# A change to a kernel

A Trainium2 kernel in raw Bass. Each change is traced through the code before it is run; then its result is given, and at the end why.

## The inputs

From the reference program:

~~~python
D_MODEL = 1024
BATCH = 1
SEQ = 256
DEPTH = 1
CHUNK = 64
HEAD_DIM = 64
N_HEADS_SB = 4
N_HEADS_CH = 8
CONV_CH = 256
CONV_WIDTH = 3
N_PREV_CHUNKS = 8
BAND = (N_PREV_CHUNKS + 1) * CHUNK
REL_CLIP = 128
Q_BLOCK = 128
D_SB = N_HEADS_SB * HEAD_DIM
D_CH = N_HEADS_CH * HEAD_DIM
D_MIX = D_SB + D_CH + CONV_CH
D_IN = 3 * D_SB + 3 * D_CH + 3 * CONV_CH
N_OUT_GROUPS = D_MIX // HEAD_DIM
D_FF = ((8 * D_MODEL // 3 + 255) // 256) * 256
EPS = 1e-6
GMLP_WIDTH = 768
GMLP_GROUPS = 4
GMLP_GROUP_DIM = GMLP_WIDTH // GMLP_GROUPS
GMLP_CHUNK = 128
HEADS_PER_GROUP = 4
DILATED_GROUPS = ((128, 1), (512, 4), (2048, 16))
N_ATTN_GROUPS = 3
N_ATTN_HEADS = N_ATTN_GROUPS * HEADS_PER_GROUP
ATTN_WIDTH = N_ATTN_HEADS * HEAD_DIM
ATTN_OUT_WIDTH = HEADS_PER_GROUP * HEAD_DIM
ATTN_BLOCK = 128
ROPE_THETA = 500000.0
ROT_DIM = HEAD_DIM // 4
N_BRANCHES = 2
IN_WIDTH = 2 * GMLP_WIDTH + 3 * ATTN_WIDTH + N_BRANCHES * D_MODEL
D_FF_2 = 2816
_drawn_inputs = setup_inputs
def setup_inputs(seed=0):
    out = dict(first_inputs(seed))
    for name, value in second_inputs(seed + 1).items():
        if name != "x":
            out[name + "_2"] = value
    return out
def setup_inputs(seed=0):
    import zlib
    import numpy as np
    out = dict(_drawn_inputs(seed))
    spreads = {}
    factors = {'q_norm_w': 4.219,
     'k_norm_w': 5.337,
     'out_norm_w': 3.388,
     'ffn_norm_w': 4.665,
     'mix_norm_g_2': 7.198,
     'gmlp_norm_g_2': 27.676,
     'ffn_norm_g_2': 16.537,
     'conv_b_2': 47.222,
     'final_norm_g_2': 8.111,
     'b_spatial_2': 3.419}
    for name, (base, spread) in spreads.items():
        noise = np.random.default_rng([zlib.crc32(name.encode()), seed]).standard_normal(out[name].shape)
        drawn = base * np.exp(spread * noise) if base else spread * noise
        out[name] = __import__('jax').numpy.asarray(drawn.astype(out[name].dtype))
    for name, factor in factors.items():
        out[name] = (out[name] * factor).astype(out[name].dtype)
    return out
~~~

## The kernel

This version passes the check below. Parts that the changes do not touch are left out, as marked.

~~~python
from contextlib import ExitStack
import numpy as np
import concourse.bass as bass
from concourse import mybir
F32 = mybir.dt.float32
F32R = mybir.dt.float32r
I32 = mybir.dt.int32
ALU = mybir.AluOpType
ACT = mybir.ActivationFunctionType
AX = mybir.AxisListType
P = 128
T = 256
TT = T // P
D = 1024
KT = D // P
HD = 64
EPS = 1e-6
NEG = -1e30
UNIT = 16 * P
HALF = UNIT // 2
UF = 256
WIDE = 512
WARM_UP = 14
RING = 3
D_SB, D_CH, D_CV = 256, 512, 256
H_SB, H_CH = D_SB // HD, D_CH // HD
D_FF = 2816
FF_STEPS = D_FF // UF
GMLP = 768
# ... lines 30 to 39 left out
OUT1 = (1, 3, 2, 0)
# ... lines 41 to 47 stand in the diff
FF_K = D_FF // P
U_IN1 = 0
U_OUT1 = U_IN1 + len(IN1)
U_FF1 = U_OUT1 + KT // 2
U_DOWN1 = U_FF1 + 2 * FF_STEPS
U_IN2 = U_DOWN1 + FF_STEPS
U_WB = U_IN2 + len(IN2)
U_WA = U_WB + 1
U_OUT2 = U_WA + GMLP // P // 2
U_FF2 = U_OUT2 + KT // 2
U_DOWN2 = U_FF2 + 2 * FF_STEPS
# ... lines 59 to 61 left out
def end2(name):
    return max(n for n, job in enumerate(IN2) if job[0] == name)
COLS = {}
_at = 0
for _name, _n in (("attn_norm", KT), ("out_norm", KT), ("ffn_norm", KT), ("mix_norm", KT), ("ffn_norm2", KT),
                  ("final_norm", KT), ("gmlp_norm", GMLP // P), ("q_norm", 1), ("k_norm", 1), ("conv1", 6),
                  ("conv2", 8 * FF_STEPS)):
# ... lines 69 to 75 left out
PLAN = {b: [] for b in range(8)}
for _b in range(2):
    PLAN[6 + _b].append(("in1", "qb"))
    PLAN[_b] += [("in1", _name) for _name, _, _ in JOBS1[1:]]
# ... lines 80 to 88 stand in the diff
PLAN[4] += [("tkb", 0)] + [("sb", _h) for _h in range(0, H_CH, 2)] + [("aa", 1)]
# ... lines 90 to 92 left out
for _g in range(NG):
    PLAN[2].append(("tq", _g))
    PLAN[3].append(("tk", _g))
# ... lines 96 to 109 stand in the diff
    PLAN[4 + _b].append(("wa", _b))
# ... lines 111 to 117 left out
END_UNIT = {}
# ... lines 119 to 126 stand in the diff
    END_UNIT.update({(0, ("gate1", _i)): U_FF1 + 2 * _i, (2, ("up1", _i)): U_FF1 + 2 * _i + 1,
# ... lines 128 to 131 left out
def ends_in(u, U, k):
    return [f for f in range(KT) if (k * (f + 1) - 1) // 16 == u - U]
# ... lines 134 to 137 left out
    return sum(1 for v, _, end in PIECES if v < u and end < UNIT)
def two_pi_parts():
    parts, rest = [], 2 * np.pi
    for _ in range(3):
        bits = 10 - int(np.floor(np.log2(rest)))
        part = float(np.floor(rest * 2.0 ** bits) / 2.0 ** bits)
# ... lines 144 to 146 left out
def build(nc, A, out):
    with ExitStack() as ctx:
        def sb(name, shape, dt=F32, scope=ctx):
            return scope.enter_context(nc.sbuf_tensor(name, shape, dt))
        def sem(name):
            return ctx.enter_context(nc.semaphore(name))
        raw = [sb(f"raw{s}", [P, UNIT]) for s in range(RING)]
        whi = [sb(f"whi{s}", [P, UNIT], F32R) for s in range(RING)]
        wlo = [sb(f"wlo{s}", [P, UNIT], F32R) for s in range(RING)]
        x = sb("x", [P, KT, T])
        hx = sb("hx", [P, KT, 2, T], F32R)
        yx = sb("yx", [P, KT, 2, T], F32R)
        hh, hl = hx[:, :, 0, :], hx[:, :, 1, :]
        yh, yl = yx[:, :, 0, :], yx[:, :, 1, :]
        sq = sb("sq", [P, KT, T])
        side = sb("side", [P, 2, T])
        rb = sb("rb", [P, T])
# ... lines 164 to 169 left out
        after = sb("after", [P, P])
        minus = sb("minus", [P, P])
        mask_sb = sb("mask_sb", [P, 3, P])
        small = sb("small", [P, 160])
# ... lines 174 to 189 left out
        Y = sb("Y", [P, TT, D_SB + D_CH], scope=s1)
# ... lines 191 to 196 left out
        gates = sb("gates", [P, 2, KT, T], scope=s2)
# ... lines 198 to 202 left out
        ga = sb("ga", [P, 2, T], scope=s2)
        ua = sb("ua", [P, 2, T], scope=s2)
        us = sb("us", [P, 2, T], scope=s2)
        ac = sb("ac", [P, 2, T + 2], scope=s2)
# ... lines 207 to 219 left out
        uT = sq
        psum = ctx.enter_context(nc.psum_tensor("psum", [P, 8, 512], F32))
        bank = [psum[:, b, :] for b in range(8)]
# ... lines 223 to 225 left out
        unit_hi, unit_lo, unit_used = sem("unit_hi"), sem("unit_lo"), sem("unit_used")
        psum_full = [sem(f"psum_full{b}") for b in range(8)]
        psum_free = [sem(f"psum_free{b}") for b in range(8)]
# ... lines 229 to 232 left out
        h_hi, h_lo = sem("h_hi"), sem("h_lo")
        squares, folded, r_ready = sem("squares"), sem("folded"), sem("r_ready")
        consts, mask_iota, mask_mod, masks2_done = sem("consts"), sem("mask_iota"), sem("mask_mod"), sem("masks2_done")
        pool_order, act_order, dve_order = sem("pool_order"), sem("act_order"), sem("dve_order")
        side_ready, gate_side, up_side = sem("side_ready"), sem("gate_side"), sem("up_side")
        x_done, qka_ready = sem("x_done"), sem("qka_ready")
# ... lines 239 to 244 left out
        gate_scaled, gate_tap, gate_in, gate_act = sem("gate_scaled"), sem("gate_tap"), sem("gate_in"), sem("gate_act")
# ... lines 246 to 248 left out
        gates_done = sem("gates_done")
        gv_sq, gv_root, gv_normed, gv_act = sem("gv_sq"), sem("gv_root"), sem("gv_normed"), sem("gv_act")
        gu_in, u_done = sem("gu_in"), sem("u_done")
        ya_ready, ya_hi, ya_lo, yb_hi = sem("ya_ready"), sem("ya_hi"), sem("ya_lo"), sem("yb_hi")
        merged, m_hi, m_lo = sem("merged"), sem("m_hi"), sem("m_lo")
# ... lines 254 to 256 left out
        def bc(ap, axis, n):
            dims = [list(d) for d in ap.ap]
            return bass.AP(tensor=ap.tensor, offset=ap.offset, ap=dims[:axis] + [[0, n]] + dims[axis:])
        def col(name, j=0):
            return cols[:, COLS[name] + j:COLS[name] + j + 1]
        def full(eng, b, what):
            if (b, what) in END_UNIT:
                eng.wait_ge(unit_used, END_UNIT[b, what] + 1)
            else:
                eng.wait_ge(psum_full[b], full_count(b, what))
        def free(eng, b, what):
            if use(b, what):
                eng.wait_ge(psum_free[b], use(b, what))
# ... lines 270 to 283 stand in the diff
            elif blk == 2 and h == HG - 1:
# ... lines 285 to 288 left out
        def _(sp):
            def load_piece(q):
                u, a, b = PIECES[q]
                last = unit_loaded[u % RING] if b == UNIT else piece_loaded[q]
# ... lines 293 to 322 left out
            def done(ins):
                nonlocal n
                n += 1
                ins.then_inc(pool_order, 1)
                pool.wait_ge(pool_order, n)
# ... lines 328 to 363 left out
        def _(act):
            n_order = [0]
            def done(ins):
                n_order[0] += 1
                ins.then_inc(act_order, 1)
                act.wait_ge(act_order, n_order[0])
            def split(u):
                if u >= N_UNITS:
                    return
                s = u % RING
                act.wait_ge(unit_loaded[s], 16 * (u // RING) + 16)
                if u >= RING:
                    act.wait_ge(unit_used, u - RING + 1)
                act.copy(whi[s][:], raw[s][:]).then_inc(unit_hi, 1)
# ... lines 378 to 381 left out
            def h_high(gain, k, h=hh):
                act.activation(h[:, k, :], x[:, k, :], ACT.Copy, scale=col(gain, k)).then_inc(h_hi, 1)
# ... lines 384 to 387 left out
            def root(n):
                b = STATS_BANK[n]
                full(act, b, ("stats", n))
                act.activation(rb[:], bank[b][:, 0:T], ACT.Sqrt, bias=EPS, scale=1.0 / D).then_inc(psum_free[b], 1)
            def evac_pair(blk, name, dst, func=ACT.Copy):
                what, banks = ((("in1", "in2")[blk - 1], name), job_banks(blk, name))
                for t in range(TT):
# ... lines 395 to 402 stand in the diff
                act.copy(side[:, f % 2, :], bank[b][:, T:2 * T]).then_inc(side_ready, 1)
            def tiles_of(u, U, k, what, done0, gain, h):
                for f in ends_in(u, U, k):
                    side_tile(what, f)
# ... lines 407 to 412 stand in the diff
            act.wait_ge(cols_loaded, 16)
            act.activation(qgain[:], col("q_norm"), ACT.Copy, scale=HD ** -0.5).then_inc(act_order, 1)
# ... lines 415 to 523 left out
            def ff_high(blk, i):
                act.wait_ge(g_prod, 1 + FF_STEPS * blk + i)
                act.copy(G[:, 2 * i:2 * i + 2, 0, :], ua[:]).then_inc(g_hi, 1)
# ... lines 527 to 532 stand in the diff
                        gate_act_of(blk, i - 1)
                    full(act, 0, (gate, i))
# ... lines 535 to 552 stand in the diff
            act.dma_start(bsp[:], A["bsp"]).then_inc(bsp_loaded, 16)
            ff(0, U_FF1, 1)
            for u in range(U_DOWN1, U_IN2):
                split(u + 2)
# ... lines 557 to 564 stand in the diff
                    act.wait_ge(r_ready, 2)
                if n in (3, 5, 7):
                    g = (n - 3) // 2
                    full(act, 2, ("tq", g))
# ... lines 569 to 576 stand in the diff
                    for t in range(TT):
                        c = slice(0, P) if t == 0 else slice(P, 3 * P)
                        ins = act.activation(S2[:, :, c], S2[:, :, c], ACT.Exp,
# ... lines 580 to 587 stand in the diff
                    elif name == "v01":
# ... lines 589 to 597 left out
                if 9 <= n < 9 + HG:
                    h = n - 9
                    for g in range(NG):
# ... lines 601 to 603 left out
# ... lines 604 to 623 stand in the diff
            split(U_WA + 1)
            split(U_WA + 2)
            split(U_OUT2)
            for b in range(4):
                if b == 2:
                    split(U_OUT2 + 1)
                act.wait_ge(merged, b + 1)
                act.copy(hh[:, 2 * b:2 * b + 2, :], gates[:, 0, 2 * b:2 * b + 2, :]).then_inc(m_hi, 1)
# ... lines 632 to 644 stand in the diff
        @block.vector
        def _(dve):
            n_order = [0]
            def done(ins):
                n_order[0] += 1
                ins.then_inc(dve_order, 1)
                dve.wait_ge(dve_order, n_order[0])
            def split(u):
                if u >= N_UNITS:
                    return
                s = u % RING
                dve.wait_ge(unit_hi, u + 1)
                dve.tensor_tensor(wlo[s][:], raw[s][:], whi[s][:], ALU.subtract).then_inc(unit_lo, 1)
# ... lines 658 to 663 left out
            def h_low(gain, n, k, hi=hh, lo=hl):
                dve.wait_ge(h_hi, KT * n + k + 1)
                dve.scalar_tensor_tensor(lo[:, k, :], x[:, k, :], col(gain, k), hi[:, k, :], ALU.mult, ALU.subtract)\
                   .then_inc(h_lo, 1)
# ... lines 668 to 673 left out
            def gather(squares0, f):
                if f == 0:
                    return
                dve.wait_ge(squares, squares0 + f + 1)
                ins = dve.tensor_tensor(sq[:, 0, :], sq[:, 0, :], sq[:, f, :], ALU.add)
                if f == KT - 2:
# ... lines 680 to 697 stand in the diff
                    if gain:
                        h_low(gain, n, f, hi, lo)
            def rms(n, tokens=False):
                freed(dve, STATS_BANK[n], ("stats", n))
                if tokens:
                    for t in range(TT):
                        done(dve.tensor_tensor_reduce(junk[:], rb[:, t * P:(t + 1) * P], ident[:], 1.0, 0.0, ALU.mult,
                                                      ALU.add, rcol[:, t:t + 1]))
                    dve.reciprocal(rcol[:], rcol[:]).then_inc(r_ready, 1)
                done(dve.reciprocal(rb[:], rb[:]))
# ... lines 708 to 713 stand in the diff
                    add_side(blk, name, j, dst(j))
                    freed(dve, j, what)
                    ins = dve.tensor_tensor(dst(j), dst(j), rb[:], ALU.mult)
                return ins
# ... lines 718 to 725 left out
            def stats_heads(j):
                src = qkv_b[:, :, j * D_CH:(j + 1) * D_CH]
# ... lines 728 to 912 left out
            def gate_scale(blk, i):
                freed(dve, 0, (("gate1", "gate2")[blk], i))
                if blk == 0:
                    dve.tensor_tensor(ga[:], ga[:], bc(rb[:], 1, 2), ALU.mult).then_inc(gate_in, 1)
                else:
                    dve.tensor_tensor(ac[:, :, 2:T + 2], ga[:], bc(rb[:], 1, 2), ALU.mult).then_inc(gate_scaled, 1)
# ... lines 919 to 922 left out
                        ins = dve.scalar_tensor_tensor(ga[:, j, :], ac[:, j, tap:tap + T], col("conv2", 8 * i + 4 * j + tap),
                                                       ga[:, j, :], ALU.mult, ALU.add)
# ... lines 925 to 940 left out
            def ff(blk, U, n):
# ... lines 942 to 960 stand in the diff
# ... lines 961 to 963 left out
                ff_low(blk, last)
# ... lines 965 to 971 stand in the diff
                sin = bc(rope[:, 4, :].rearrange("p (t j) -> p t j", t=TT), 2, 2 * HG)
                cos = bc(rope[:, 5, :].rearrange("p (t j) -> p t j", t=TT), 2, 2 * HG)
                m = [rtmp[:, k, :].rearrange("p (t h j) -> p t h j", t=TT, h=2 * HG) for k in range(4)]
                dve.tensor_tensor(m[0], lo_, cos, ALU.mult)
                dve.tensor_tensor(m[1], up_, sin, ALU.mult)
                dve.tensor_tensor(m[2], lo_, sin, ALU.mult)
                done(dve.tensor_tensor(m[3], up_, cos, ALU.mult))
                dve.tensor_tensor(lo_, m[0], m[1], ALU.subtract)
                dve.tensor_tensor(up_, m[2], m[3], ALU.add).then_inc(q2_ready, 1)
# ... lines 981 to 996 left out
            def mix_out(b):
# ... lines 998 to 1003 left out
                ins.then_inc(psum_free[4 + b], 1)
            def ya_product(j):
                freed(dve, 4 + j, ("mix", j))
# ... lines 1007 to 1017 stand in the diff
                    done(dve.reciprocal(r, r))
                    dve.tensor_tensor(O2[:].rearrange("p t (h d) -> p h t d", d=HD),
# ... lines 1020 to 1033 stand in the diff
                    done(dve.tensor_tensor_reduce(s_scr, vg[:, 0, :], vg[:, 0, :], 1.0, 0.0, ALU.mult, ALU.add,
                                                  small[:, 0:1]))
# ... lines 1036 to 1063 stand in the diff
                dve.tensor_tensor(yl[:, 2 * b:2 * b + 2, :], uT[:, 2 * b:2 * b + 2, :], yh[:, 2 * b:2 * b + 2, :],
                                  ALU.subtract).then_inc(ya_lo, 1)
# ... lines 1066 to 1098 stand in the diff
            for k in range(2, KT):
# ... lines 1100 to 1103 left out
        def _(pe):
            def transpose(out_, in_):
                return pe.transpose(out_, in_, ident[:])
            def three(dst, stat, mov, first, last, **kw):
                pe.matmul(dst, stat[0], mov[0], start=first, stop=False, **kw)
                pe.matmul(dst, stat[0], mov[1], start=False, stop=False, **kw)
                return pe.matmul(dst, stat[1], mov[0], start=False, stop=last, **kw)
            def tiles(b, stat, mov, first, last):
                pe.matmul(bank[b][:], stat[0], mov, start=first, stop=False, skip_group_check=True)
                return pe.matmul(bank[b][:, 0:T], stat[1], mov[:, 0, :], start=False, stop=last, skip_group_check=True)
            def ready(u):
                pe.wait_ge(unit_lo, u + 1)
# ... lines 1116 to 1133 left out
            def first_unit(u):
                for kk in range(KT // 2):
# ... lines 1136 to 1138 left out
                    for t in range(TT):
# ... lines 1140 to 1142 left out
                        if k == KT - 1 and t == 0:
                            ins.then_inc(psum_full[6], 1)
                ins.then_inc(unit_used, 1)
# ... lines 1146 to 1156 stand in the diff
                        yield ins
# ... lines 1158 to 1165 stand in the diff
                steps = [(kk, f) for f in range(KT) for kk in range(2)] if last else \
                        [(kk, f) for kk in range(2) for f in range(KT)]
                for kk, f in steps:
# ... lines 1169 to 1175 left out
                                first and kk == 0 and f % 2 == 0, last and kk == 1, skip_group_check=True)
# ... lines 1177 to 1189 stand in the diff
                        arrived(k)
# ... lines 1191 to 1198 left out
            def wide_units(U, what, n_k, src, arrived):
                for at in range(KT * n_k):
# ... lines 1201 to 1211 left out
                    if at % 16 == 15:
# ... lines 1213 to 1218 stand in the diff
                pe.wait_ge(folded, n + 1)
                pe.matmul(bank[b][:, 0:T], ones[:], sq[:, 0, :], start=True, stop=False)
                pe.wait_ge(squares, (4, 8, 16, 24, 32)[n])
# ... lines 1222 to 1365 left out
            out_unit(2)
# ... lines 1367 to 1373 stand in the diff
                    else:
# ... lines 1375 to 1384 stand in the diff
            def turn_p2(h, g):
# ... lines 1386 to 1390 left out
            def scores2(h):
                rows, r = slice(HD * (h % 2), HD * (h % 2) + HD), h // 2
                for g in range(NG):
# ... lines 1394 to 1398 left out
                    pe.matmul(bank[4 + g][:, P:3 * P], qT2[rows, g, r, P:T], kT2[rows, g, r, :], start=True,
                              stop=True).then_inc(psum_full[4 + g], 1)
# ... lines 1401 to 1410 stand in the diff
                    g = n // 2 - 1
# ... lines 1412 to 1450 left out
                if n == 17:
                    pe.wait_ge(gv_normed, TT)
                    pe.wait_ge(wsp_masked, 1)
                    for f in range(GMLP // P):
# ... lines 1455 to 1465 left out
                                at = end
# ... lines 1467 to 1475 stand in the diff
    return w[:, j * UF:(j + 1) * UF].reshape(KT, P, UF).transpose(1, 0, 2).reshape(P, UNIT)
# ... lines 1477 to 1483 left out
    for _, kind, blocks in jobs:
# ... lines 1485 to 1511 left out
    conv2 = np.concatenate([a["conv_w_2"][0], a["conv_b_2"]], axis=0)
    conv2 = conv2.reshape(4, FF_STEPS, 2, P).transpose(3, 1, 2, 0).reshape(P, 8 * FF_STEPS)
# ... lines 1514 to 1541 left out
~~~

## The check

Each version is built for the chip and then run in the instruction-level simulator with its race detector on. The run must end, and the outputs must be finite and agree with the reference within bounds. A version can fail by a data race, a semaphore race, a deadlock, NaN or inf, wrong values, a read of memory that it has not written, or a refusal by the build. The simulator fills memory that was never written with NaN and refuses most reads of bytes that still belong to an earlier tile.

## Change 1, to the kernel above

~~~diff
--- before.py
+++ after.py
@@ -41,7 +41,12 @@
 Y_PARTS = (1, 2, 0)
 JOBS2 = [(f"qk{g}", "p", (6 + g, 9 + g)) for g in range(NG)]
 JOBS2 += [("v01", "p", (12, 13)), ("vg", "p", (14, 3)), ("gv", "p", (4, 5))]
-JOBS2 += [(f"gate{j}", "f", (19 + j if j < 4 else 11 + j,)) for j in range(8)] + [(f"gu{j}", "f", (j,)) for j in range(3)]
+JOBS2 += [(f"gate{j}", "n" if j < 2 else "f", (19 + j if j < 4 else 11 + j,)) for j in range(8)]
+JOBS2 += [(f"gu{j}", "f" if j < 2 else "n", (j,)) for j in range(3)]
+BANKS2 = {name: (0, 1) for name, kind, _ in JOBS2 if kind == "p"}
+BANKS2.update({"gate0": (0,), "gate1": (1,), "gu2": (0,)})
+BANKS2.update({name: ((0, 1), (3, 7))[i % 2] for i, name in enumerate(n for n, kind, _ in JOBS2 if kind == "f")})
+WB_BANKS = (2, 3, 1, 0)
 def unit_jobs(jobs):
     return [(name, kind, h) for name, kind, blocks in jobs for h in range(len(blocks))]
 IN1, IN2 = unit_jobs(JOBS1), unit_jobs(JOBS2)
@@ -80,9 +85,10 @@
 PLAN[0] += [("ty", 0), ("out1", 0)]
 PLAN[1] += [("aa", 3), ("out1", 1)]
 PLAN[0] += [("gate1", _i) for _i in range(FF_STEPS)]
-for _b in range(2):
-    PLAN[_b] += [("in2", _name) for _name, _, _ in JOBS2] + [("wb", _b)]
-PLAN[0] += [("gate2", _i) for _i in range(FF_STEPS)]
+for _name, _kind, _ in JOBS2:
+    if _kind == "p" or _name in ("gate0", "gate1"):
+        for _b in BANKS2[_name]:
+            PLAN[_b].append(("in2", _name))
 PLAN[2] += [("stats", 0), ("tqb", 0), ("za", 0), ("cvn", 0), ("aa", 0), ("out1", 2)]
 PLAN[2] += [("up1", _i) for _i in range(FF_STEPS)] + [("stats", 2)]
 PLAN[3] += [("tqb", 1), ("za", 1), ("pvb", 0), ("pvb", 1), ("out1", 3)]
@@ -96,14 +102,21 @@
 for _h in range(HG):
     PLAN[2] += [("pt2", _h, 0), ("pt2", _h, 2)]
     PLAN[3].append(("pt2", _h, 1))
-PLAN[2] += [("tyb", 0), ("wb", 2)] + [("up2", _i) for _i in range(FF_STEPS)] + [("stats", 4)]
-PLAN[3] += [("wb", 3)]
+PLAN[2].append(("tyb", 0))
 for _f in range(KT):
     PLAN[4 + _f % 4].append(("down1", _f))
 for _h in range(HG):
     for _g in range(NG):
         PLAN[4 + _g].append(("s2", _h, _g))
 PLAN[7].append(("o2", 0))
+for _name, _kind, _ in JOBS2:
+    if _kind == "f" or _name == "gu2":
+        for _b in BANKS2[_name]:
+            PLAN[_b].append(("in2", _name))
+for _i, _b in enumerate(WB_BANKS):
+    PLAN[_b].append(("wb", _i))
+PLAN[0] += [("gate2", _i) for _i in range(FF_STEPS)]
+PLAN[2] += [("up2", _i) for _i in range(FF_STEPS)] + [("stats", 4)]
 for _b in range(3):
     PLAN[4 + _b].append(("mix", _b))
 for _b in range(4):
@@ -119,8 +132,8 @@
 for _name, _, _ in JOBS1:
     END_UNIT[7 if _name == "qb" else 1, ("in1", _name)] = U_IN1 + end1(_name)
 for _name, _, _ in JOBS2:
-    END_UNIT[1, ("in2", _name)] = U_IN2 + end2(_name)
-END_UNIT.update({(3, ("out1", 3)): U_FF1 - 1, (3, ("wb", 3)): U_WB, (7, ("wa", 3)): U_OUT2 - 1,
+    END_UNIT[BANKS2[_name][-1], ("in2", _name)] = U_IN2 + end2(_name)
+END_UNIT.update({(3, ("out1", 3)): U_FF1 - 1, (WB_BANKS[3], ("wb", 3)): U_WB, (7, ("wa", 3)): U_OUT2 - 1,
                  (7, ("down1", 7)): U_IN2 - 1, (7, ("down2", 7)): N_UNITS - 1})
 END_UNIT.update({(4 + _f % 4, ("out2", _f)): U_OUT2 + _f // 2 for _f in range(1, KT, 2)})
 for _i in range(FF_STEPS):
@@ -270,14 +283,15 @@
         def freed(eng, b, what):
             eng.wait_ge(psum_free[b], use(b, what) + 1)
         def job_banks(blk, name):
-            return (6, 7) if (blk, name) == (1, "qb") else (0, 1)
+            if blk == 2:
+                return BANKS2[name]
+            return (6, 7) if name == "qb" else (0, 1)
         F1 = [name for name, kind, _ in JOBS1 if kind == "f"]
         F2 = [name for name, kind, _ in JOBS2 if kind == "f"]
         def side_of_job(blk, name, j):
             return 2 * F1.index(name) + j if blk == 1 else 2 * len(F1) + KT + 2 * F2.index(name) + j
         def side_of_tile(what, f):
-            return {"down1": 2 * len(F1), "out2": 2 * len(F1) + KT + 2 * len(F2),
-                    "down2": 2 * len(F1) + 2 * KT + 2 * len(F2)}[what] + f
+            return {"down1": 2 * len(F1), "down2": 2 * len(F1) + KT + 2 * len(F2)}[what] + f
         def pv_read(eng, blk, h):
             if blk == 1 and h % 4 == 3:
                 full(eng, 3, ("pvb", h // 4))
@@ -395,8 +409,12 @@
                     full(act, banks[t], what)
                     act.activation(dst(t), bank[banks[t]][:], func, scale=rcol[:, t:t + 1]).then_inc(psum_free[banks[t]], 1)
             def side_half(blk, name, j):
-                full(act, j, (("in1", "in2")[blk - 1], name))
-                act.copy(side[:, j, :], bank[j][:, T:2 * T]).then_inc(side_ready, 1)
+                b = job_banks(blk, name)[j]
+                full(act, b, (("in1", "in2")[blk - 1], name))
+                if blk == 2 and name != F2[0]:
+                    before = F2[F2.index(name) - 1]
+                    freed(act, BANKS2[before][j], ("in2", before))
+                act.copy(side[:, j, :], bank[b][:, T:2 * T]).then_inc(side_ready, 1)
             def side_tile(what, f):
                 b = 4 + f % 4
                 full(act, b, (what, f))
@@ -407,6 +425,11 @@
                     act.wait_ge(x_done, done0 + f + 1)
                     if gain:
                         h_high(gain, f, h)
+                    act.activation(sq[:, f, :], x[:, f, :], ACT.Square).then_inc(squares, 1)
+            def out2_tiles(u):
+                for f in ends_in(u, U_OUT2, KT):
+                    freed(act, 4 + f % 4, ("out2", f))
+                    h_high("ffn_norm2", f, yh)
                     act.activation(sq[:, f, :], x[:, f, :], ACT.Square).then_inc(squares, 1)
             act.dma_start(cols[:], A["cols"]).then_inc(cols_loaded, 16)
             act.dma_start(pos[:], A["pos"]).then_inc(pos_loaded, 16)
@@ -527,6 +550,13 @@
             def ff(blk, U, n):
                 up = ("up1", "up2")[blk]
                 gate = ("gate1", "gate2")[blk]
+                def newest_tap(i):
+                    act.wait_ge(gate_scaled, i + 1)
+                    for j in range(2):
+                        c = 8 * i + 4 * j
+                        ins = act.activation(ga[:, j, :], ac[:, j, 2:T + 2], ACT.Identity, bias=col("conv2", c + 3),
+                                             scale=col("conv2", c + 2))
+                    ins.then_inc(gate_tap, 1)
                 for i in range(FF_STEPS):
                     split(U + 2 * i + 2)
                     if i > 0:
@@ -535,18 +565,15 @@
                     act.copy(side[:], psum[:, 0:2, T:2 * T]).then_inc(gate_side, 1)
                     if i > 0:
                         ff_high(blk, i - 1)
+                    split(U + 2 * i + 3)
+                    if blk == 1 and i > 0:
+                        newest_tap(i)
+                    full(act, 2, (up, i))
+                    act.copy(us[:], psum[:, 2:4, T:2 * T]).then_inc(up_side, 1)
                     if i == 0:
                         root(n)
-                    split(U + 2 * i + 3)
-                    if blk == 1:
-                        act.wait_ge(gate_scaled, i + 1)
-                        for j in range(2):
-                            c = 8 * i + 4 * j
-                            ins = act.activation(ga[:, j, :], ac[:, j, 2:T + 2], ACT.Identity, bias=col("conv2", c + 3),
-                                                 scale=col("conv2", c + 2))
-                        ins.then_inc(gate_tap, 1)
-                    full(act, 2, (up, i))
-                    act.copy(us[:], psum[:, 2:4, T:2 * T]).then_inc(up_side, 1)
+                        if blk == 1:
+                            newest_tap(0)
                 gate_act_of(blk, FF_STEPS - 1)
                 ff_high(blk, FF_STEPS - 1)
             act.dma_start(wsp[:], A["wsp"]).then_inc(wsp_loaded, 16)
@@ -557,8 +584,17 @@
                 if u == U_IN2 - 1:
                     root_table()
                 tiles_of(u, U_DOWN1, FF_K, "down1", 0, "mix_norm", hh)
+            def u_gelu(j):
+                if len(BANKS2[f"gu{j}"]) == 2:
+                    act.wait_ge(gu_in, 3 + j)
+                else:
+                    freed(act, BANKS2[f"gu{j}"][0], ("in2", f"gu{j}"))
+                act.activation(uT[:, 2 * j:2 * j + 2, :], uT[:, 2 * j:2 * j + 2, :], ACT.Gelu).then_inc(u_done, 1)
             for n, (name, kind, part) in enumerate(IN2):
                 u = U_IN2 + n
+                if n == 15:
+                    full(act, 2, ("tyb", 0))
+                    act.copy(yh[:, 6:8, :], bank[2][:]).then_inc(yb_hi, 1)
                 split(u + 2)
                 if n == 1:
                     root(2)
@@ -569,8 +605,6 @@
                     act.activation(qT2[:, g, :, :], bank[2][:], ACT.Copy, scale=HD ** -0.5).then_inc(psum_free[2], 1)
                     full(act, 3, ("tk", g))
                     act.copy(kT2[:, g, :, :], bank[3][:]).then_inc(psum_free[3], 1)
-                if kind == "f":
-                    side_half(2, name, 0)
                 if 9 <= n < 9 + HG:
                     h = n - 9
                     act.wait_ge(s2_max, h + 1)
@@ -580,8 +614,19 @@
                                              bias=small[:, 64 + 2 * h + t:65 + 2 * h + t],
                                              accum_out=small[:, 80 + 2 * h + t:81 + 2 * h + t])
                     ins.then_inc(s2_exp, 1)
+                if n == 15:
+                    act.wait_ge(gv_sq, 1)
+                    act.activation(small[:, 2:4], small[:, 0:2], ACT.Sqrt, bias=EPS, scale=1.0 / GMLP).then_inc(gv_root, 1)
                 if kind == "f":
+                    side_half(2, name, 0)
+                    if n in (17, 21):
+                        j = 1 if n == 17 else 0
+                        act.wait_ge(gu_in, 1 if n == 17 else 2)
+                        act.activation(gates[:, j, :, :], gates[:, j, :, :], ACT.Sigmoid).then_inc(gates_done, 1)
                     side_half(2, name, 1)
+                if n == 22:
+                    u_gelu(0)
+                    u_gelu(1)
                 if part == 1:
                     if name.startswith("qk"):
                         evac_pair(2, name, lambda t: qk2[:, t, :])
@@ -604,20 +649,7 @@
                         act.copy(PT2[:, g, :], bank[2 + g % 2][:, 0:3 * P]).then_inc(psum_free[2 + g % 2], 1)
                 if n == 13:
                     act.activation(vg[:], vg[:], ACT.Gelu).then_inc(gv_act, 1)
-                if n == 14:
-                    act.wait_ge(gv_sq, 1)
-                    act.activation(small[:, 2:4], small[:, 0:2], ACT.Sqrt, bias=EPS, scale=1.0 / GMLP).then_inc(gv_root, 1)
-                if n == 15:
-                    full(act, 2, ("tyb", 0))
-                    act.copy(yh[:, 6:8, :], bank[2][:]).then_inc(yb_hi, 1)
-                if n in (16, 20):
-                    j = 1 if n == 16 else 0
-                    act.wait_ge(gu_in, 1 if n == 16 else 2)
-                    act.activation(gates[:, j, :, :], gates[:, j, :, :], ACT.Sigmoid).then_inc(gates_done, 1)
-                if name.startswith("gu"):
-                    j = int(name[2:])
-                    act.wait_ge(gu_in, 3 + j)
-                    act.activation(uT[:, 2 * j:2 * j + 2, :], uT[:, 2 * j:2 * j + 2, :], ACT.Gelu).then_inc(u_done, 1)
+            u_gelu(2)
             for j in range(3):
                 act.wait_ge(ya_ready, j + 1)
                 act.copy(yh[:, 2 * j:2 * j + 2, :], uT[:, 2 * j:2 * j + 2, :]).then_inc(ya_hi, 1)
@@ -632,13 +664,13 @@
             root_table()
             for u in range(U_OUT2, U_FF2):
                 split(u + 2)
-                tiles_of(u, U_OUT2, KT, "out2", KT, "ffn_norm2", yh)
+                out2_tiles(u)
             ff(1, U_FF2, 3)
             for u in range(U_DOWN2, N_UNITS):
                 split(u + 2)
                 if u == N_UNITS - 1:
                     root_table()
-                tiles_of(u, U_DOWN2, FF_K, "down2", 2 * KT, None, None)
+                tiles_of(u, U_DOWN2, FF_K, "down2", KT, None, None)
             for k in range(2):
                 act.activation(ga[:, k, :], x[:, k, :], ACT.Copy, scale=col("final_norm", k)).then_inc(gained, 1)
             root(4)
@@ -680,18 +712,23 @@
                     ins.then_inc(folded, 1)
                 else:
                     done(ins)
-            def tiles_of(u, U, k, what, squares0, gain, n, hi, lo, scaled):
+            def out2_tiles(u):
+                for f in ends_in(u, U_OUT2, KT):
+                    b = 4 + f % 4
+                    full(dve, b, ("out2", f))
+                    dve.tensor_tensor(x[:, f, :], x[:, f, :], bank[b][:, 0:T], ALU.add).then_inc(psum_free[b], 1)
+                    freed(dve, b, ("out2", f))
+                    if f >= 1:
+                        gather(16, f - 1)
+                    h_low("ffn_norm2", 3, f, yh, yl)
+            def tiles_of(u, U, k, what, squares0, gain, n, hi, lo):
                 for f in ends_in(u, U, k):
                     b = 4 + f % 4
                     dve.wait_ge(side_ready, side_of_tile(what, f) + 1)
-                    if scaled:
-                        dve.tensor_tensor(side[:, f % 2, :], bank[b][:, 0:T], side[:, f % 2, :], ALU.add)\
-                           .then_inc(psum_free[b], 1)
-                        freed(dve, b, (what, f))
-                        done(dve.tensor_tensor(side[:, f % 2, :], side[:, f % 2, :], rb[:], ALU.mult))
-                    else:
-                        dve.tensor_tensor(x[:, f, :], x[:, f, :], bank[b][:, 0:T], ALU.add).then_inc(psum_free[b], 1)
-                        freed(dve, b, (what, f))
+                    dve.tensor_tensor(side[:, f % 2, :], bank[b][:, 0:T], side[:, f % 2, :], ALU.add)\
+                       .then_inc(psum_free[b], 1)
+                    freed(dve, b, (what, f))
+                    done(dve.tensor_tensor(side[:, f % 2, :], side[:, f % 2, :], rb[:], ALU.mult))
                     dve.tensor_tensor(x[:, f, :], x[:, f, :], side[:, f % 2, :], ALU.add).then_inc(x_done, 1)
                     if f >= 1:
                         gather(squares0, f - 1)
@@ -708,6 +745,19 @@
             def add_side(blk, name, j, dst):
                 dve.wait_ge(side_ready, side_of_job(blk, name, j) + 1)
                 dve.tensor_tensor(dst, bank[j][:, 0:T], side[:, j, :], ALU.add).then_inc(psum_free[j], 1)
+            def evac_two(name, dst):
+                what, banks = ("in2", name), BANKS2[name]
+                if len(banks) == 1:
+                    full(dve, banks[0], what)
+                    return dve.tensor_tensor(dst, bank[banks[0]][:].rearrange("p (j t) -> p j t", j=2), bc(rb[:], 1, 2),
+                                             ALU.mult).then_inc(psum_free[banks[0]], 1)
+                for j in range(2):
+                    dve.wait_ge(side_ready, side_of_job(2, name, j) + 1)
+                    dve.tensor_tensor(dst[:, j, :], bank[banks[j]][:, 0:T], side[:, j, :], ALU.add)\
+                       .then_inc(psum_free[banks[j]], 1)
+                for j in range(2):
+                    freed(dve, banks[j], what)
+                return dve.tensor_tensor(dst, dst, bc(rb[:], 1, 2), ALU.mult)
             def evac_features(blk, name, dst):
                 what = (("in1", "in2")[blk - 1], name)
                 for j in range(2):
@@ -942,19 +992,20 @@
                 for i in range(FF_STEPS):
                     if i > 0:
                         up_sum(blk, i - 1)
+                        if i == 1:
+                            rms(n)
+                            gate_scale(blk, 0)
                         if blk == 1:
                             gate_conv(i - 1)
                     split(U + 2 * i + 2)
                     if i > 0:
                         ff_prod(blk, i - 1)
                     gate_sum(blk, i)
-                    if i == 0:
-                        rms(n)
-                    gate_scale(blk, i)
                     if i > 0:
+                        gate_scale(blk, i)
                         ff_low(blk, i - 1)
                     split(U + 2 * i + 3)
-                    if (blk, i) == (0, 0):
+                    if (blk, i) == (0, 2):
                         masks2()
                 last = FF_STEPS - 1
                 up_sum(blk, last)
@@ -965,7 +1016,7 @@
             ff(0, U_FF1, 1)
             for u in range(U_DOWN1, U_IN2):
                 split(u + 2)
-                tiles_of(u, U_DOWN1, FF_K, "down1", 8, "mix_norm", 2, hh, hl, True)
+                tiles_of(u, U_DOWN1, FF_K, "down1", 8, "mix_norm", 2, hh, hl)
             def rope_heads(g):
                 v = qk2[:].rearrange("p t (h d) -> p t h d", d=HD)
                 lo_, up_ = v[:, :, :, 0:ROT // 2], v[:, :, :, ROT // 2:ROT]
@@ -1007,11 +1058,23 @@
                 dve.wait_ge(u_done, j + 1)
                 dve.tensor_tensor(uT[:, 2 * j:2 * j + 2, :], uT[:, 2 * j:2 * j + 2, :], mixed[:, 2 * j:2 * j + 2, :],
                                   ALU.mult).then_inc(ya_ready, 1)
-            for n, (name, kind, part) in enumerate(IN2):
+            def gate_evac(j):
+                ins = evac_two(f"gate{j}", gates[:, 1 if j < 4 else 0, 2 * (j % 4):2 * (j % 4) + 2, :])
+                if j % 4 == 3:
+                    ins.then_inc(gu_in, 1)
+            def gu_evac(j):
+                ins = evac_two(f"gu{j}", uT[:, 2 * j:2 * j + 2, :])
+                if len(BANKS2[f"gu{j}"]) == 2:
+                    ins.then_inc(gu_in, 1)
+            for n in range(len(IN2)):
                 if 9 <= n < 9 + HG:
                     if n == 9:
                         dve.wait_ge(masks2_done, 1)
                     max2(n - 9)
+                if n in (2, 4, 6):
+                    for b in range(2):
+                        freed(dve, b, ("in2", f"qk{n // 2 - 1}"))
+                    rope_heads(n // 2 - 1)
                 if n == 14:
                     full(dve, 7, ("o2", 0))
                     r = small[:, 80:80 + 2 * HG]
@@ -1020,14 +1083,14 @@
                                       bank[7][:].rearrange("p (h t d) -> p h t d", h=HG, t=TT),
                                       bc(r.rearrange("p (h t) -> p h t", t=TT), 3, HD), ALU.mult)\
                        .then_inc(psum_free[7], 1)
+                if 13 <= n < 21:
+                    gate_evac(n - 13)
+                if n > 20:
+                    gu_evac(n - 21)
                 split(U_IN2 + n + 2)
                 if n == 1:
                     rms(2, tokens=True)
                     dve.wait_ge(rope_ready, 1)
-                if n in (2, 4, 6):
-                    for b in range(2):
-                        freed(dve, b, ("in2", f"qk{n // 2 - 1}"))
-                    rope_heads(n // 2 - 1)
                 if n == 14:
                     dve.wait_ge(gv_act, 1)
                     s_scr = S2[:].rearrange("p g c -> p (g c)")[:, 0:GMLP]
@@ -1036,28 +1099,22 @@
                     dve.tensor_tensor_reduce(s_scr, vg[:, 1, :], vg[:, 1, :], 1.0, 0.0, ALU.mult, ALU.add,
                                              small[:, 1:2]).then_inc(gv_sq, 1)
                 if n == 15:
+                    full(dve, 2, ("tyb", 0))
+                    dve.wait_ge(yb_hi, 1)
+                    dve.tensor_tensor(yl[:, 6:8, :], bank[2][:], yh[:, 6:8, :], ALU.subtract).then_inc(psum_free[2], 1)
                     dve.wait_ge(gv_root, 1)
                     done(dve.reciprocal(small[:, 2:4], small[:, 2:4]))
                     for t in range(TT):
                         dve.tensor_scalar(vg[:, t, :], vg[:, t, :], small[:, 2 + t:3 + t], None, ALU.mult)\
                            .then_inc(gv_normed, 1)
-                    full(dve, 2, ("tyb", 0))
-                    dve.wait_ge(yb_hi, 1)
-                    dve.tensor_tensor(yl[:, 6:8, :], bank[2][:], yh[:, 6:8, :], ALU.subtract).then_inc(psum_free[2], 1)
                 if n == 18:
                     dve.wait_ge(bsp_loaded, 16)
                     for b in range(3):
                         mix_out(b)
-                if name.startswith("gate"):
-                    j = int(name[4:])
-                    ins = evac_features(2, name, lambda h: gates[:, 1 if j < 4 else 0, 2 * (j % 4) + h, :])
-                    if j % 4 == 3:
-                        ins.then_inc(gu_in, 1)
-                if name.startswith("gu"):
-                    j = int(name[2:])
-                    evac_features(2, name, lambda h: uT[:, 2 * j + h, :]).then_inc(gu_in, 1)
-                    if j > 0:
-                        ya_product(j - 1)
+                if n == 22:
+                    ya_product(0)
+            gu_evac(2)
+            ya_product(1)
             ya_product(2)
             for b in range(3):
                 dve.wait_ge(ya_hi, b + 1)
@@ -1066,33 +1123,40 @@
             split(U_WA + 1)
             split(U_WA + 2)
             dve.wait_ge(gates_done, 1)
-            for b in range(4):
-                full(dve, b, ("wb", b))
-                dve.tensor_tensor(gates[:, 1, 2 * b:2 * b + 2, :], gates[:, 1, 2 * b:2 * b + 2, :], bank[b][:],
+            for i, b in enumerate(WB_BANKS):
+                full(dve, b, ("wb", i))
+                dve.tensor_tensor(gates[:, 1, 2 * i:2 * i + 2, :], gates[:, 1, 2 * i:2 * i + 2, :], bank[b][:],
                                   ALU.mult).then_inc(psum_free[b], 1)
+                freed(dve, b, ("wb", i))
+            def merge(b):
+                g0 = gates[:, 0, 2 * b:2 * b + 2, :]
+                full(dve, 4 + b, ("wa", b))
+                dve.tensor_tensor(g0, g0, bank[4 + b][:], ALU.mult).then_inc(psum_free[4 + b], 1)
+                freed(dve, 4 + b, ("wa", b))
+                dve.tensor_tensor(g0, g0, gates[:, 1, 2 * b:2 * b + 2, :], ALU.add).then_inc(merged, 1)
+            def merged_low(b):
+                dve.wait_ge(m_hi, b + 1)
+                dve.tensor_tensor(hl[:, 2 * b:2 * b + 2, :], gates[:, 0, 2 * b:2 * b + 2, :], hh[:, 2 * b:2 * b + 2, :],
+                                  ALU.subtract).then_inc(m_lo, 1)
+            dve.wait_ge(gates_done, 2)
+            merge(0)
             split(U_OUT2)
-            dve.wait_ge(gates_done, 2)
-            for b in range(5):
-                if b < 4:
-                    g0 = gates[:, 0, 2 * b:2 * b + 2, :]
-                    full(dve, 4 + b, ("wa", b))
-                    dve.tensor_tensor(g0, g0, bank[4 + b][:], ALU.mult).then_inc(psum_free[4 + b], 1)
-                    freed(dve, 4 + b, ("wa", b))
-                    dve.tensor_tensor(g0, g0, gates[:, 1, 2 * b:2 * b + 2, :], ALU.add).then_inc(merged, 1)
-                if b >= 1:
-                    dve.wait_ge(m_hi, b)
-                    dve.tensor_tensor(hl[:, 2 * b - 2:2 * b, :], gates[:, 0, 2 * b - 2:2 * b, :], hh[:, 2 * b - 2:2 * b, :],
-                                      ALU.subtract).then_inc(m_lo, 1)
-                if b == 2:
-                    split(U_OUT2 + 1)
+            merge(1)
+            merged_low(0)
+            merge(2)
+            merged_low(1)
+            merged_low(2)
+            split(U_OUT2 + 1)
+            merge(3)
+            merged_low(3)
             for u in range(U_OUT2, U_FF2):
                 split(u + 2)
-                tiles_of(u, U_OUT2, KT, "out2", 16, "ffn_norm2", 3, yh, yl, False)
+                out2_tiles(u)
             done(dve.memset(ac[:, :, 0:2], 0.0))
             ff(1, U_FF2, 3)
             for u in range(U_DOWN2, N_UNITS):
                 split(u + 2)
-                tiles_of(u, U_DOWN2, FF_K, "down2", 24, None, None, None, None, True)
+                tiles_of(u, U_DOWN2, FF_K, "down2", 24, None, None, None, None)
             freed(dve, 2, ("stats", 4))
             dve.reciprocal(rb[:], rb[:]).then_inc(rb_ready, 1)
             dve.wait_ge(rb_ready, 1)
@@ -1146,11 +1210,20 @@
             def feature_unit(u, banks, waits, src, norm=None):
                 s = u % RING
                 ready(u)
+                if norm is not None:
+                    waits[0]()
+                    waits[1]()
+                    for k in range(KT):
+                        pe.wait_ge(h_lo, KT * norm + k + 1)
+                        for j in range(2):
+                            w = slice(k * UF + j * P, k * UF + (j + 1) * P)
+                            ins = tiles(banks[j], (whi[s][:, w], wlo[s][:, w]), src[:, k, :, :], k == 0, k == KT - 1)
+                    yield ins
+                    yield ins
+                    return
                 for j in range(2):
                     waits[j]()
                     for k in range(KT):
-                        if norm is not None and j == 0:
-                            pe.wait_ge(h_lo, KT * norm + k + 1)
                         w = slice(k * UF + j * P, k * UF + (j + 1) * P)
                         ins = tiles(banks[j], (whi[s][:, w], wlo[s][:, w]), src[:, k, :, :], k == 0, k == KT - 1)
                     if j == 0:
@@ -1158,8 +1231,19 @@
                 yield ins
             def job_unit(u, blk, name):
                 what = (("in1", "in2")[blk - 1], name)
-                first, last = feature_unit(u, (0, 1), [lambda j=j: free(pe, j, what) for j in range(2)], hx)
+                banks = job_banks(blk, name)
+                first, last = feature_unit(u, banks, [lambda b=b: free(pe, b, what) for b in banks], hx)
                 return first, last
+            def narrow_unit(u, name):
+                s, what, (b,) = u % RING, ("in2", name), BANKS2[name]
+                ready(u)
+                free(pe, b, what)
+                for j in range(2):
+                    for k in range(KT):
+                        w = slice(k * UF + j * P, k * UF + (j + 1) * P)
+                        ins = three(bank[b][:, j * T:(j + 1) * T], (whi[s][:, w], wlo[s][:, w]), (hh[:, k, :], hl[:, k, :]),
+                                    k == 0 and j == 0, k == KT - 1, skip_group_check=True)
+                ins.then_inc(unit_used, 1)
             def out_k_unit(u, src, first, last):
                 s = u % RING
                 ready(u)
@@ -1177,13 +1261,13 @@
                     if last and kk == 1 and f % 2 and f < KT - 1:
                         ins.then_inc(psum_full[b], 1)
                 ins.then_inc(unit_used, 1)
-            def narrow_units(U, bank0, what, n_k, src, arrived=None):
+            def narrow_units(U, banks, what, n_k, src, arrived=None):
                 for at in range(KT * n_k):
                     f, k = at // n_k, at % n_k
                     u, s = U + at // 16, (U + at // 16) % RING
                     if at % 16 == 0:
                         ready(u)
-                    b = bank0 + f // 2
+                    b = banks[f // 2]
                     if k == 0 and f % 2 == 0:
                         free(pe, b, (what, f // 2))
                     if f == 0 and arrived:
@@ -1213,6 +1297,22 @@
                         ins.then_inc(unit_used, 1)
                     elif k == n_k - 1:
                         ins.then_inc(psum_full[b], 1)
+            def out2_units():
+                for u in range(U_OUT2, U_FF2):
+                    s, f0 = u % RING, 2 * (u - U_OUT2)
+                    ready(u)
+                    steps = [(k, j) for k in range(KT) for j in range(2)] if f0 == 0 else \
+                            [(k, j) for j in range(2) for k in range(KT)]
+                    for k, j in steps:
+                        b, w = 4 + (f0 + j) % 4, slice((j * KT + k) * P, (j * KT + k + 1) * P)
+                        if k == 0:
+                            free(pe, b, ("out2", f0 + j))
+                        if f0 == 0 and j == 0:
+                            pe.wait_ge(m_lo, k // 2 + 1)
+                        ins = three(bank[b][:, 0:T], (whi[s][:, w], wlo[s][:, w]), (hh[:, k, :], hl[:, k, :]),
+                                    k == 0, k == KT - 1)
+                        if k == KT - 1:
+                            ins.then_inc(unit_used if j else psum_full[b], 1)
             def stats(n):
                 b, last = STATS_BANK[n], 1 if n < 2 else KT - 1
                 free(pe, b, ("stats", n))
@@ -1367,7 +1467,8 @@
             out_unit(3)
             def ff(blk, U, n, src, what):
                 gate, up = ("gate1", "gate2")[blk], ("up1", "up2")[blk]
-                before = (lambda j: freed(pe, j, ("out1", j)), lambda j: freed(pe, j, ("wb", j)))[blk]
+                before = (lambda j: freed(pe, j, ("out1", j)),
+                          lambda j: freed(pe, j, ("wb", WB_BANKS.index(j))))[blk]
                 for i in range(FF_STEPS):
                     if i == 0:
                         waits = [lambda j=j: before(j) for j in range(4)]
@@ -1375,10 +1476,10 @@
                         waits = [lambda: free(pe, 0, (gate, i)), lambda: None, lambda: free(pe, 2, (up, i)), lambda: None]
                     _, last = feature_unit(U + 2 * i, (0, 1), waits[0:2], src, norm=n if i == 0 else None)
                     last.then_inc(unit_used, 1)
+                    _, last = feature_unit(U + 2 * i + 1, (2, 3), waits[2:4], src)
+                    last.then_inc(unit_used, 1)
                     if i == 0:
                         stats(n)
-                    _, last = feature_unit(U + 2 * i + 1, (2, 3), waits[2:4], src)
-                    last.then_inc(unit_used, 1)
                 wide_units(U + 2 * FF_STEPS, what, FF_K, lambda k: G[:, k, :, :],
                            lambda k: pe.wait_ge(g_lo, 1 + FF_STEPS * blk + k // 2))
             ff(0, U_FF1, 1, hx, "down1")
@@ -1401,10 +1502,12 @@
             for n, (name, kind, part) in enumerate(IN2):
                 if kind == "p":
                     pair_unit(U_IN2 + n, 2, name, part, norm=2 if n < 2 else None)
+                elif kind == "f":
+                    first, last = job_unit(U_IN2 + n, 2, name)
+                    first.then_inc(psum_full[BANKS2[name][0]], 1)
+                    last.then_inc(unit_used, 1)
                 else:
-                    first, last = job_unit(U_IN2 + n, 2, name)
-                    first.then_inc(psum_full[0], 1)
-                    last.then_inc(unit_used, 1)
+                    narrow_unit(U_IN2 + n, name)
                 if n == 0:
                     stats(2)
                 if n in (2, 4, 6):
@@ -1467,9 +1570,9 @@
                         if f % 2:
                             ins.then_inc(psum_full[b2], 1)
             freed(pe, 2, ("tyb", 0))
-            narrow_units(U_WB, 0, "wb", 2, lambda k: yx[:, 6 + k, :, :])
-            narrow_units(U_WA, 4, "wa", GMLP // P, lambda k: yx[:, k, :, :], lambda k: pe.wait_ge(ya_lo, k // 2 + 1))
-            wide_units(U_OUT2, "out2", KT, lambda k: hx[:, k, :, :], lambda k: pe.wait_ge(m_lo, k // 2 + 1))
+            narrow_units(U_WB, WB_BANKS, "wb", 2, lambda k: yx[:, 6 + k, :, :])
+            narrow_units(U_WA, (4, 5, 6, 7), "wa", GMLP // P, lambda k: yx[:, k, :, :], lambda k: pe.wait_ge(ya_lo, k // 2 + 1))
+            out2_units()
             ff(1, U_FF2, 3, yx, "down2")
             stats(4)
 def f_unit(w, j):
~~~

### Trace

1. The hunks, in order.
- JOBS2 kinds: gate0, gate1 and gu2 become "n". New BANKS2 and WB_BANKS (2,3,1,0).
- PLAN: in2 and wb entries move, now on banks 0, 1, 3, 7 and 2.
- END_UNIT: keyed on the last bank of each job.
- job_banks and side_of_tile: out2 leaves the side_ready count.
- ACT: side_half gains a `freed` wait; new out2_tiles and u_gelu; in ff, root and newest_tap move later; tyb, sigmoid and gv_root move.
- DVE: out2_tiles, evac_two, gate_evac and gu_evac one job later; rms and masks2 move in ff; merges are reordered.
- PE: interleaved feature_unit, narrow_unit, out2_units; stats(n) follows the up unit.

2. Job numbering. The p jobs fill n=0..11. gate0 is n=12, gate1 13, gate2..gate7 14..19, gu0 20, gu1 21, gu2 22. F2 = gate2..7, gu0, gu1. Banks alternate: gate2, 4, 6 and gu0 on (0,1); gate3, 5, 7 and gu1 on (3,7).

3. Does PLAN follow the order of use? Bank 0: p jobs, gate0, gate2, gate4, gate6, gu0, gu2, wb 3, the ff gates. Bank 1: p jobs, gate1, gate2, gate4, gate6, gu0, wb 2. Bank 3: tk, pt2, gate3, 5, 7, gu1, wb 1. Bank 7: o2, gate3, 5, 7, gu1, wa 3. Bank 2: tyb, wb 0, up2. PE issues in these orders, since `narrow_units(U_WB, WB_BANKS, ...)` takes `banks[f // 2]` and frees `(what, f // 2)`. Each entry is freed once by evac_two, the wb multiply or the existing reader.

4. Full signals. An f job increments `psum_full[BANKS2[name][0]]` and unit_used; END_UNIT holds the last bank. Narrow jobs increment only unit_used, and END_UNIT holds their sole bank. wb 3 ends at at=15 with unit_used, matching `(WB_BANKS[3], ("wb", 3)): U_WB`. Consistent.

5. side_ready: two per F2 job, so down2 starts at 2·len(F1)+KT+2·len(F2). out2 no longer increments it. x_done gains 8 in down1 and then 8 in down2, and ACT's done0 is now KT=8. squares still counts 8 in out2, so `gather(16, f - 1)` and the stats threshold 24 hold.

6. Can ACT overwrite side early? For gate3 half 0 it waits `freed(act, BANKS2[before][j], ...)`, which is bank 0 of gate2, incremented by the DVE add that read side[:,0]. For gate2, the first of F2, the last side reader was down1's x add, and ACT waited x_done. Ordered.

7. The DVE/ACT loop by hand.
- n=15: ACT reads tyb, splits, waits gv_sq (DVE n=14), then copies gate3's sides as gate2 is freed by DVE's gate_evac(2) at n=15.
- n=16: DVE gate_evac(3) needs sides from ACT n=15, then increments gu_in to 1.
- n=17: ACT half 0 of gate5 needs gate4 bank 0 freed (DVE n=17), then gu_in 1, then half 1.
- n=21: ACT waits gu_in 2, made by gate7 at DVE n=20.
- n=22: u_gelu(0) and u_gelu(1) need 3 and 4, made at DVE n=21 and n=22.
- After the loop, gu2 gives psum_free[0], on which u_gelu(2) waits. DVE's ya_product(2) follows.
No cycle appears.

8. Could DVE n=14 block PE? It waits `full(dve, 7, ("o2", 0))` before gate_evac(1), and PE's unit 14 (gate2, bank 1) needs gate1 evacuated. If the last o2 product is issued after unit 14, this hangs. The PE lines that place it are left out. ACT copies the last pt2 at n=12, which fits an o2 finished by PE's n=13, ahead of unit 14. No printed line shows the cycle. Similarly, tyb stands ahead of the `n == 17` block, and ACT's earlier wait for it delays split(17) and what follows it on ACT; PE units 15 and 16 have their splits from n=13 and n=14.

9. narrow_unit: the first matmul of j=0 starts the bank and j=1 never starts. The Trainium skill's PSUM page says first_mm clears the bits over the whole bank and a later matmul without it overwrites where the bit is clear. Columns 256..511 are therefore overwritten first and then summed. The operands hh and hl are complete since unit 1.

10. evac_two, single bank: one PSUM operand and rb from SBUF, legal for VectorE. With two banks, the two adds are followed by `freed` on both before the multiply reads dst, which supplies the semaphore that the skill's Vector page asks for in a same-engine read after write.

11. out2_units. Unit u holds f0=2(u-U_OUT2) and f0+1, with columns (j·8+k)·128, matching wide_units' old layout. j=0 signals psum_full and j=1 unit_used, matching END_UNIT for odd f. The first unit steps k with both banks 4 and 5 open, which are different banks. m_lo waits run 1..4. `three` sums hi·hi, hi·lo and lo·hi into one 256-column tile, so DVE needs no side add. ACT's `freed(act, 4 + f % 4, ("out2", f))` is the completion of DVE's x write, so h_high and Square read finished data. yh's old readers (wb and wa) precede out2 on PE.

12. Merge order. ACT's split(U_OUT2) needs U_WA used, and split(U_OUT2+1) needs U_WA+1 used. DVE: merge(0), split, merge(1), low(0), merge(2), low(1), low(2). low(2) waits m_hi 3; ACT reaches it after its own split, which does not wait on DVE's later split, and merged 3. Then split(U_OUT2+1), merge(3), low(3). No cycle.

13. ff. PE: gate 0, up 0, stats. ACT: side copy, split(U+3), us copy, root, then newest_tap(0). DVE i=0: gate_sum. DVE i=1: up_sum(0), rms, gate_scale(0), gate_conv(0). root needs stats, which needs no DVE i=1 work; newest_tap(0) waits gate_scaled 1, made after rms; gate_conv follows it. Middle trip i=5 is as before, with ff_prod(4) preceding gate_sum(5)'s write of ga. up_sum(0) now runs before rms: were it to multiply by rb, the values would be stale. Its body is left out. gate_sum and gate_scale are separate, and the sum's name suggests the scale sits elsewhere, after rms.

14. The norm branch of feature_unit takes both bank waits, interleaves banks 0 and 1, and yields the last instruction twice; every caller there uses only `last`. ff's `before` uses `WB_BANKS.index(j)`, mapping 0→3, 1→2, 2→0, 3→1, which agrees with PLAN.

15. Rope before split at n=2 waits ACT's evac at n=1, which needs r_ready from DVE n=1. Closed. masks2 at i=2 still precedes the n=9 wait.

16. Weighing: no printed line yields a fault. The riskiest new access is the direct x accumulation and its reread in out2, closed by `freed(act, 4 + f % 4, ("out2", f))`. Remaining doubts are left-out bodies: the o2 position (a hang) and up_sum's use of rb (wrong values or a race). The forecast is a pass.

Verdict before the run: it passes the check (chance of passing: 73 in 100).

### Result

The version passed the check. It also gave the right result on a Trainium2 chip.

## Why change 1 passed

A near version deadlocked:

~~~text
DeadlockException: Deadlock detected!
simulate(): machine quiescent with 45 timeline(s) still parked — deadlock:
  core 0 I-1090: parked on SemWait { wait: SyncWait { sync_type: semaphore, id: 159, ant_name: Some("x_done"), wait_mode: sem_ge_imm, wait_value: Some(13), wait_reg: None }, receive_overhead_ns: 8 }
  core 0 I-229: parked on SemWait { wait: SyncWait { sync_type: semaphore, id: 116, ant_name: Some("unit_lo"), wait_mode: sem_ge_imm, wait_value: Some(82), wait_reg: None }, receive_overhead_ns: 0 }
[cut]
~~~

From that version to this one:

~~~diff
--- before.py
+++ after.py
@@ -429,5 +429,5 @@
             def out2_tiles(u):
                 for f in ends_in(u, U_OUT2, KT):
-                    act.wait_ge(x_done, KT + f + 1)
+                    freed(act, 4 + f % 4, ("out2", f))
                     h_high("ffn_norm2", f, yh)
                     act.activation(sq[:, f, :], x[:, f, :], ACT.Square).then_inc(squares, 1)
@@ -671,5 +671,5 @@
                 if u == N_UNITS - 1:
                     root_table()
-                tiles_of(u, U_DOWN2, FF_K, "down2", 2 * KT, None, None)
+                tiles_of(u, U_DOWN2, FF_K, "down2", KT, None, None)
             for k in range(2):
                 act.activation(ga[:, k, :], x[:, k, :], ACT.Copy, scale=col("final_norm", k)).then_inc(gained, 1)
@@ -717,6 +717,6 @@
                     b = 4 + f % 4
                     full(dve, b, ("out2", f))
-                    dve.tensor_tensor(x[:, f, :], x[:, f, :], bank[b][:, 0:T], ALU.add).then_inc(x_done, 1)
-                    dve.wait_ge(x_done, KT + f + 1)
+                    dve.tensor_tensor(x[:, f, :], x[:, f, :], bank[b][:, 0:T], ALU.add).then_inc(psum_free[b], 1)
+                    freed(dve, b, ("out2", f))
                     if f >= 1:
                         gather(16, f - 1)
~~~

The place most easily broken is the reuse of banks 4 to 7 in out2. `out2_units` puts tile f on bank `4 + (f0 + j) % 4` and calls `free(pe, b, ("out2", f0 + j))` at k == 0, so tile 4 needs bank 4 released after tile 0. The release is DVE's x add ending in `.then_inc(psum_free[b], 1)`; `freed(...)` on DVE and ACT then also orders the rereads of x.

In the near version that add incremented `x_done` instead, and no line shown released the bank. Tiles 0 to 3 raised `x_done` from 8 to 12. ACT's `act.wait_ge(x_done, KT + f + 1)` at f = 4 asks for 13, the printed value. PE likely stood at the bank 4 wait, which the cut message does not show.

The `unit_lo` wait for 82 is likely the loader's, waiting for `split(81)`: with 12 units in IN1 (inferred from D_IN = 3072), U_OUT2 is 76, and DVE stops in u = 78 after `split(80)`. The rule, one release per bank use, comes from the code; the message confirms the stop at tile 4.

The trace in hindsight. The forecast was right. Steps 11 and 16 decided it, naming `freed(act, 4 + f % 4, ("out2", f))`. Step 11 closed the read of x after its write, but ran no trip at f = 4, where PE needs bank 4 back; step 3's "freed once by evac_two, the wb multiply or the existing reader" does not take up out2's new reader. Step 5's count of x_done (8, then 8, base KT) is right.

Step 8 (the place of o2, pt2 and tyb) and step 13 (whether `up_sum` reads rb) rested on left-out lines; the pass settles both for the simulator, and the right result on the chip agrees.

To carry over. When a tile loop's evacuation is rewritten and banks repeat within the loop, run the first trip that reuses a bank and find the increment that releases it, as well as the one that orders the data.
